# Hybrid block: SSD scan, latent attention, gated FFN, embedding gate

A Trainium2 kernel in Tile, and a series of changes to it. Each change is traced through the code, then its result is given.

The kernel computes one block over 512 tokens: a normalised input projection, a state-space scan and latent attention, a gated FFN in eleven chunks, and a gated embedding with a final norm. TensorE does most products as three F32R matmuls on high and low parts. ScalarE and VectorE make those parts and empty the PSUM banks. Most activations are `[P, 512]` tiles under the one tag `s` of `spool`, weights stream through the `raw`, `hi` and `lo` tags of `wpool` with three buffers each, and eight PSUM banks share one tag. Generators run by `drive` interleave the scan and the attention with projection work, and Tile derives every semaphore and slot wait from the order in which the code writes and reads tiles.

## The inputs

The reference program's inputs, by name, type and shape:

~~~text
x: float32 [1, 512, 2048]
p: float32 [1, 1, 512, 256]
positions: int32 [1, 512]
mix_norm_w: float32 [1, 2048]
w_in: float32 [1, 2048, 3408]
conv_w: float32 [1, 4, 1536]
conv_b: float32 [1, 1536]
dt_bias: float32 [1, 16]
a_log: float32 [1, 16]
d_skip: float32 [1, 16]
ssd_norm_w: float32 [1, 1024]
q_a_norm_w: float32 [1, 512]
w_q_b: float32 [1, 512, 1536]
kv_a_norm_w: float32 [1, 256]
w_kv_b: float32 [1, 256, 2048]
w_out: float32 [1, 2048, 2048]
ffn_norm_w: float32 [1, 2048]
w_ffn_up: float32 [1, 2048, 11264]
ffn_conv_w: float32 [1, 3, 11264]
ffn_conv_b: float32 [1, 11264]
w_ffn_down: float32 [1, 5632, 2048]
ple_norm_w: float32 [1, 2048]
w_ple_gate: float32 [1, 2048, 2048]
b_ple_gate: float32 [1, 2048]
w_ple_proj: float32 [1, 256, 2048]
ple_post_norm_w: float32 [1, 2048]
final_norm_w: float32 [2048]
~~~

## The kernel

This version passes the check below.

~~~python
import math
from contextlib import ExitStack
import concourse.bass as bass
import concourse.tile as tile
from concourse import mybir
from concourse._compat import with_exitstack
F32 = mybir.dt.float32
F32R = mybir.dt.float32r
I32 = mybir.dt.int32
AF = mybir.ActivationFunctionType
ALU = mybir.AluOpType
AX = mybir.AxisListType
P = 128
S = 512
NT = S // P
DM = 2048
KT = DM // P
D_SSM = 1024
NH = 16
HD = 64
CH = 64
NST = 128
QR = 512
KVR = 256
MH = 8
NOPE = 128
ROPE = 64
VD = 128
DFF = 5632
PLE = 256
EPS = 1e-6
SCALE = 1.0 / math.sqrt(NOPE + ROPE)
BIG = 3.0e38
PI = 3.1415925
RND = 12582912.0
INV710 = 0.0014084508238220826
D710 = 6.0288706728107443e-05
INV2PI = 0.15915494309189535
C2A = 6.28125
C2B = 0.0019350051879882812
C2C = 3.019915981956753e-07
_LAYOUT = [
    ("ident", 128), ("mixg", 16), ("ones", 128), ("mhalf", 4),
    ("strict", 128), ("tri", 128), ("minmask", 128), ("freq", 1), ("sgn", 1),
    ("ffng", 16), ("pleg", 16), ("qag", 4), ("kvag", 2), ("ssdg", 8),
    ("convw", 48), ("convb", 12), ("dskip", 8), ("dtb", 1), ("alog", 1),
    ("fcw", 264), ("fcb", 88),
]
_OFF = {}
_o = 0
for _n, _w in _LAYOUT:
    _OFF[_n] = (_o, _w)
    _o += _w
NCONST = _o
NEARLY = 128 + 16 + 128 + 4
@with_exitstack
def block_kernel(ctx, tc, ins, out, dbg=None, stop=None):
    nc = tc.nc
    PS = bass.MemoryType.PSUM
    x, p, positions, consts = ins["x"], ins["p"], ins["positions"], ins["consts"]
    w_in, w_q_b, w_kv_b, w_out = ins["w_in"], ins["w_q_b"], ins["w_kv_b"], ins["w_out"]
    w_up, w_down = ins["w_ffn_up"], ins["w_ffn_down"]
    w_gate, w_proj = ins["w_ple_gate"], ins["w_ple_proj"]
    cpool = ctx.enter_context(tc.tile_pool(name="cpool", bufs=1))
    small = ctx.enter_context(tc.tile_pool(name="small", bufs=1))
    wpool = ctx.enter_context(tc.tile_pool(name="wpool", bufs=1))
    spool = ctx.enter_context(tc.tile_pool(name="spool", bufs=57))
    dpool = ctx.enter_context(tc.tile_pool(name="dpool", bufs=1, space=bass.MemoryType.DRAM))
    psum = ctx.enter_context(tc.tile_pool(name="psum", bufs=8, space=PS))
    cnt = [0]
    def nm(s):
        cnt[0] += 1
        return f"{s}_{cnt[0]}"
    def slot(name, dt=F32):
        return spool.tile([P, 512], dt, tag="s", name=nm(name))
    def bank(name):
        return psum.tile([P, 512], F32, tag="ps", name=nm(name))
    def tiny(name, w=4, bufs=6):
        return small.tile([P, w], F32, tag=f"t{w}_{bufs}", name=nm(name), bufs=bufs)
    def D(name, ap):
        if dbg is not None:
            dbg(nc, name, ap)
    cst = cpool.tile([P, NCONST], F32, name="cst")
    nc.scalar.dma_start(cst[:, :NEARLY], consts[:, :NEARLY])
    def C(name, a=0, b=None):
        o, w = _OFF[name]
        return cst[:, o + a:o + (w if b is None else b)]
    ident = C("ident")
    ones = C("ones")
    onesr = cpool.tile([P, P], F32R, name="onesr")
    nc.vector.tensor_copy(onesr, ones)
    def shaped(t, shape):
        if len(shape) == 2:
            return t[:, :shape[0] * shape[1]].rearrange("p (a b) -> p a b", a=shape[0])
        return t[:, :shape[0]]
    def wload(src, shape):
        raw = wpool.tile([P, 1024], F32, tag="raw", name=nm("raw"), bufs=3)
        v = shaped(raw, shape)
        nc.sync.dma_start(v, src)
        return v
    def wparts(shape):
        hi = wpool.tile([P, 1024], F32R, tag="hi", name=nm("whi"), bufs=3)
        lo = wpool.tile([P, 1024], F32R, tag="lo", name=nm("wlo"), bufs=3)
        return shaped(hi, shape), shaped(lo, shape)
    def wsplit(src, shape):
        raw = wload(src, shape)
        hi, lo = wparts(shape)
        nc.scalar.copy(hi, raw)
        nc.vector.tensor_tensor(lo, raw, hi.bitcast(F32), ALU.subtract)
        return hi, lo
    def wunit(w, k0, nk, c0, ncol):
        return wsplit(w[k0 * P:(k0 + nk) * P, c0:c0 + ncol].rearrange("(k p) c -> p k c", p=P),
                      (nk, ncol))
    class Stream:
        def __init__(self, specs):
            self.specs, self.i = specs, 0
            self.nxt = wunit(*specs[0])
        def get(self):
            cur = self.nxt
            self.i += 1
            self.nxt = wunit(*self.specs[self.i]) if self.i < len(self.specs) else None
            return cur
    def acc3(ps, a, b, first, last):
        nc.tensor.matmul(ps, a[0], b[0], start=first, stop=False)
        nc.tensor.matmul(ps, a[0], b[1], start=False, stop=False)
        nc.tensor.matmul(ps, a[1], b[0], start=False, stop=last)
    def cols(w, k, m):
        return w[0][:, k, m * P:(m + 1) * P], w[1][:, k, m * P:(m + 1) * P]
    def split(src, name, new=None):
        hi = (new or slot)(name + "h", F32R)
        lo = (new or slot)(name + "l", F32R)
        nc.scalar.copy(hi, src)
        nc.vector.tensor_tensor(lo, src, hi.bitcast(F32), ALU.subtract)
        return hi, lo
    def split_gain(src, g, name):
        hi = slot(name + "h", F32R)
        lo = slot(name + "l", F32R)
        nc.scalar.activation(hi, src, AF.Copy, scale=g)
        nc.vector.scalar_tensor_tensor(lo, src, g, hi.bitcast(F32), ALU.mult, ALU.subtract)
        return hi, lo
    class SumSq:
        def __init__(self, name):
            self.name, self.n, self.acc = name, 0, None
        def add(self, src):
            sq = slot(self.name + "sq")
            nc.scalar.activation(sq, src, AF.Square)
            if self.n == 0:
                self.acc = sq
            else:
                nc.gpsimd.tensor_tensor(self.acc, self.acc, sq, ALU.add)
            self.n += 1
        def tok(self, dim):
            ps = bank(self.name + "ss")
            for t in range(NT):
                nc.tensor.matmul(ps[:, t:t + 1], self.acc[:, t * P:(t + 1) * P], ones[:, 0:1],
                                 start=True, stop=True)
            ms = tiny("ms")
            nc.vector.tensor_scalar(ms, ps[:, :NT], 1.0 / dim, EPS, ALU.mult, ALU.add)
            self.rt = tiny("rt")
            nc.gpsimd.tensor_tensor(self.rt, ms, C("mhalf"), ALU.pow)
            return self.rt
        def diag(self):
            hi = small.tile([P, NT], F32R, tag="rth", name=nm("rth"), bufs=2)
            lo = tiny("rtl")
            nc.vector.tensor_copy(hi, self.rt)
            nc.vector.tensor_tensor(lo, self.rt, hi.bitcast(F32), ALU.subtract)
            self.dg = []
            for v in (hi.bitcast(F32), lo):
                d = slot("dg", F32R)
                nc.vector.tensor_tensor(d.rearrange("p (t q) -> p t q", t=NT),
                                        ident.unsqueeze(1).to_broadcast([P, NT, P]),
                                        v.unsqueeze(2).to_broadcast([P, NT, P]), ALU.mult)
                self.dg.append(d)
        def bcast(self):
            pb = bank(self.name + "bc")
            for i in range(2):
                nc.tensor.matmul(pb, onesr, self.dg[i], start=i == 0, stop=i == 1)
            rb = slot(self.name + "rb")
            nc.scalar.copy(rb, pb)
            return rb
    def drive(main, filler):
        debt = 0.0
        for wait in main:
            debt += wait
            while debt > 0.0 and filler is not None:
                d = next(filler, None)
                if d is None:
                    filler = None
                else:
                    debt -= d
    xd = dpool.tile([KT, P, S], F32, name="xd")
    ph1 = ctx.enter_context(ExitStack())
    ext = ph1.enter_context(tc.tile_pool(name="ext1", bufs=1))
    def eslot(name, dt=F32):
        return ext.tile([P, 512], dt, tag="e", name=nm(name), bufs=8)
    xg = []
    n0 = SumSq("n0")
    idle = slot("idle", mybir.dt.bfloat16)
    nc.vector.memset(idle, 0.0)
    nc.scalar.activation(slot("idle")[:, :8], idle[:, :8], AF.Copy, scale=0.0)
    pwarm = bank("warm")
    for _ in range(8):
        nc.tensor.matmul(pwarm, idle[:, :P], idle, start=True, stop=True)
    psA = [bank(f"pa{m}") for m in range(7)]
    wA = []
    xr = [None]
    def prep_x(kt):
        if kt == 0:
            xr[0] = shaped(wpool.tile([P, 1024], F32, tag="raw", name=nm("raw"), bufs=3), (NT, 256))
            for i in range(2):
                nc.sync.dma_start(xr[0][:, :, i * P:(i + 1) * P],
                                  x[:, i * P:(i + 1) * P].rearrange("(t p) f -> p t f", p=P))
        elif kt % 2 == 0:
            xr[0] = wload(x[:, kt * P:(kt + 2) * P].rearrange("(t p) f -> p t f", p=P), (NT, 256))
        pt = bank("xt")
        for t in range(NT):
            nc.tensor.transpose(pt[:, t * P:(t + 1) * P], xr[0][:, t, (kt % 2) * P:(kt % 2 + 1) * P], ident)
        xg.append(split_gain(pt, C("mixg", kt, kt + 1), "xg"))
        xt = slot("xt")
        nc.vector.tensor_copy(xt, pt)
        nc.gpsimd.dma_start(xd[kt], xt)
        n0.add(xt)
    def prep_w(kt):
        raw = wload(w_in[kt * P:(kt + 1) * P, 2560:3408], (848,))
        hi, lo = wparts((848,))
        for a, b, o in (((0, 256, 16), (256, 832, 16)) if kt == 0 else ((0, 832, 16),)) + ((832, 848, -832),):
            nc.scalar.copy(hi[:, a:b], raw[:, a + o:b + o])
            nc.vector.tensor_tensor(lo[:, a:b], raw[:, a + o:b + o], hi[:, a:b].bitcast(F32), ALU.subtract)
        wA.append((hi, lo))
    lead = 3
    nx = nw = 0
    for kt in range(KT):
        while nx < min(KT, kt + 1 + min(lead, kt + 1)):
            prep_x(nx)
            nx += 1
        while nw < min(KT, kt + 2):
            prep_w(nw)
            nw += 1
        if kt == 3:
            nc.sync.dma_start(cst[:, NEARLY:], consts[:, NEARLY:])
        if kt == KT - 1:
            n0.tok(DM)
            n0.diag()
        hi, lo = wA[kt]
        for m in range(7):
            if kt == KT - 1 and m == 5:
                rb0 = n0.bcast()
            c0, c1 = m * P, min(848, (m + 1) * P)
            acc3(psA[m][:c1 - c0], (hi[:, c0:c1], lo[:, c0:c1]), xg[kt], kt == 0, kt == KT - 1)
    order = [4, 5, 0, 1, 2, 3] + [-4, -3, -2, -1]
    st = Stream([(w_in, u * 4, 4, 1024 + g * 256, 256) for g in order for u in range(4)])
    nq, nk = SumSq("nq"), SumSq("nk")
    qa, kva = [], []
    for m in range(6):
        t = slot("qa")
        nc.vector.tensor_tensor(t, psA[m], rb0, ALU.mult)
        (qa if m < 4 else kva).append(t)
        (nq if m < 4 else nk).add(t)
    kd = slot("kd")
    nc.vector.tensor_tensor(kd[:80], psA[6][:80], rb0[:80], ALU.mult)
    D("qa", qa[0])
    D("kd", kd[:80])
    def softplus_dt():
        dta = slot("dta")
        nc.gpsimd.memset(dta[:64], 0.0)
        xb = slot("xb")
        nc.vector.tensor_copy(xb[:16], kd[64:80])
        nc.vector.tensor_scalar(xb[:16], xb[:16], C("dtb")[:16], None, ALU.add)
        ax = slot("ax")
        nc.vector.scalar_tensor_tensor(ax[:16], xb[:16], -1.0, xb[:16], ALU.mult, ALU.max)
        ex = slot("ex")
        nc.scalar.activation(ex[:16], ax[:16], AF.Exp, scale=-1.0)
        ea = tiny("ea", 1)
        nc.scalar.activation(ea[:16], C("alog")[:16], AF.Exp)
        den = slot("den")
        nc.vector.tensor_scalar(den[:16], ex[:16], 2.0, None, ALU.add)
        nc.vector.reciprocal(den[:16], den[:16])
        nc.vector.tensor_tensor(ex[:16], ex[:16], den[:16], ALU.mult)
        nc.vector.tensor_tensor(den[:16], ex[:16], ex[:16], ALU.mult)
        pl = ax
        nc.vector.tensor_scalar(pl[:16], den[:16], 1.0 / 17, None, ALU.mult)
        for c in (15, 13, 11, 9, 7, 5, 3):
            nc.vector.scalar_tensor_tensor(pl[:16], pl[:16], 1.0 / c, den[:16], ALU.add, ALU.mult)
        nc.vector.scalar_tensor_tensor(pl[:16], pl[:16], 1.0, ex[:16], ALU.add, ALU.mult)
        nc.vector.tensor_scalar(xb[:16], xb[:16], 0.0, None, ALU.max)
        nc.vector.scalar_tensor_tensor(dta[:16], pl[:16], 2.0, xb[:16], ALU.mult, ALU.add)
        nc.vector.tensor_scalar(dta[32:48], dta[:16], ea[:16], -1.0, ALU.mult, ALU.mult)
        D("dta", dta[:64])
        return dta
    dta = softplus_dt()
    xs = ext.tile([P, 8, S], F32, tag="big", name="xs", bufs=1)
    bc = {}
    zt = [None] * 8
    conv_done = set()
    def conv_x(j, ps):
        u = slot("u")
        nc.vector.tensor_tensor(u, ps, rb0, ALU.mult)
        o = slot("cv")
        cw = C("convw", j * 4, j * 4 + 4)
        nc.scalar.activation(o, u, AF.Identity, scale=cw[:, 3:4], bias=C("convb", j, j + 1))
        for d in (1, 2, 3):
            nc.vector.scalar_tensor_tensor(o[:, d:], u[:, :S - d], cw[:, 3 - d:4 - d], o[:, d:],
                                           ALU.mult, ALU.add)
        if j < 8:
            dst = xs[:, j]
        else:
            dst = slot("bc")
            bc[j - 8] = dst
        nc.scalar.activation(dst, o, AF.Silu)
        conv_done.add(j)
    def in_proj_rest():
        for g in order:
            ps = [bank("pd"), bank("pd")]
            for u in range(4):
                w = st.get()
                for m in range(2):
                    for k in range(4):
                        acc3(ps[m], cols(w, k, m), xg[u * 4 + k], u == 0 and k == 0, u == 3 and k == 3)
                if u == 3:
                    for m in range(2):
                        if g >= 0:
                            conv_x(g * 2 + m, ps[m])
                        else:
                            j = (g + 4) * 2 + m
                            zt[j] = slot("z")
                            nc.vector.tensor_tensor(zt[j], ps[m], rb0, ALU.mult)
                yield 5.2
    def rope_tables():
        posi = slot("posi", I32)
        nc.sync.dma_start(posi, positions[0:1, :].to_broadcast([P, S]))
        ang = slot("ang")
        nc.vector.tensor_copy(ang, posi)
        nc.vector.tensor_scalar(ang, ang, C("freq"), None, ALU.mult)
        q1 = slot("q1")
        nc.vector.tensor_scalar(q1, ang, INV710, RND, ALU.mult, ALU.add)
        nc.vector.tensor_scalar(q1, q1, RND, None, ALU.subtract)
        q1h = slot("q1h", F32R)
        nc.vector.tensor_copy(q1h, q1)
        q1l = slot("q1l")
        nc.vector.tensor_tensor(q1l, q1, q1h.bitcast(F32), ALU.subtract)
        nc.vector.scalar_tensor_tensor(ang, q1h.bitcast(F32), -710.0, ang, ALU.mult, ALU.add)
        nc.vector.scalar_tensor_tensor(ang, q1l, -710.0, ang, ALU.mult, ALU.add)
        nc.vector.tensor_scalar(q1, q1, D710, None, ALU.mult)
        q3 = slot("q3")
        nc.vector.tensor_tensor(q3, ang, q1, ALU.add)
        nc.vector.tensor_scalar(q3, q3, INV2PI, RND, ALU.mult, ALU.add)
        nc.vector.tensor_scalar(q3, q3, RND, None, ALU.subtract)
        for cc in (C2A, C2B, C2C):
            nc.vector.scalar_tensor_tensor(ang, q3, -cc, ang, ALU.mult, ALU.add)
        nc.vector.tensor_tensor(ang, ang, q1, ALU.add)
        nc.vector.tensor_scalar(ang, ang, PI, -PI, ALU.min, ALU.max)
        sint, cost = slot("sint"), slot("cost")
        nc.scalar.activation(sint, ang, AF.Sin)
        nc.scalar.activation(cost, ang, AF.Sin, scale=0.5)
        nc.vector.tensor_tensor(cost, cost, cost, ALU.mult)
        nc.vector.tensor_scalar(cost, cost, -2.0, 1.0, ALU.mult, ALU.add)
        nc.vector.tensor_scalar(sint, sint, C("sgn"), None, ALU.mult)
        return sint, cost
    def rotate(dst, src, rows, co, si):
        tmp = slot("rt")
        for b0 in range(0, rows, 64):
            nc.vector.tensor_tensor(tmp[b0:b0 + 32], src[b0 + 32:b0 + 64], si[b0 + 32:b0 + 64], ALU.mult)
            nc.vector.tensor_tensor(tmp[b0 + 32:b0 + 64], src[b0:b0 + 32], si[b0:b0 + 32], ALU.mult)
        nc.vector.tensor_tensor(dst[:rows], src[:rows], co[:rows], ALU.mult)
        nc.vector.tensor_tensor(dst[:rows], dst[:rows], tmp[:rows], ALU.add)
    A = {}
    def mla_prep():
        yield 15.0
        nq.tok(QR)
        A["rk_t"] = nk.tok(KVR)
        yield 5.0
        nq.diag()
        nk.diag()
        yield 3.0
        A["rq"] = nq.bcast()
        A["rk"] = nk.bcast()
        yield 2.0
        sint, cost = rope_tables()
        yield 15.0
        kr = slot("kr")
        rotate(kr, kd, 64, cost, sint)
        nc.vector.tensor_copy(kr[64:128], kr[:64])
        A["kr"] = kr
        A["krh"], A["krl"] = split(kr, "kr")
        D("kr", kr)
        A["cosq"], A["sinq"] = slot("cosq"), slot("sinq")
        nc.vector.tensor_tensor(A["cosq"], cost, A["rq"], ALU.mult)
        nc.vector.tensor_tensor(A["sinq"], sint, A["rq"], ALU.mult)
        yield 7.0
    def mla_split():
        A["kg"] = [split_gain(kva[j], C("kvag", j, j + 1), "kg") for j in range(2)]
        yield 0.0
        A["qg"] = [split_gain(qa[j], C("qag", j, j + 1), "qg") for j in range(4)]
        yield 3.0
    dense = in_proj_rest()
    drive(mla_prep(), dense)
    while not conv_done.issuperset((8, 9, 10, 11, 0, 1, 2, 3)):
        next(dense)
    D("xs", xs[:, 0])
    D("b0", bc[0])
    dtt = small.tile([P, 4, 64], F32, name="dtt")
    cda = small.tile([P, 8, 16], F32, name="cda")
    dtt = small.tile([P, NT, 64], F32, name="dtt")
    cda = small.tile([P, NT, 16], F32, name="cda")
    adh = small.tile([P, NT, 16], F32R, name="adh")
    adl = small.tile([P, NT, 16], F32, name="adl")
    strictr = cpool.tile([P, P], F32R, name="strictr")
    def ssd_setup():
        yield 5.0
        pdt = bank("pdt")
        for q in range(NT):
            nc.tensor.transpose(pdt[:, q * 64:(q + 1) * 64], dta[:64, q * P:(q + 1) * P], ident[:64, :64])
        nc.vector.tensor_copy(dtt, pdt[:, :256].rearrange("p (q c) -> p q c", q=NT))
        nc.vector.tensor_copy(adh, dtt[:, :, 32:48])
        nc.vector.tensor_tensor(adl, dtt[:, :, 32:48], adh.bitcast(F32), ALU.subtract)
        nc.vector.tensor_copy(strictr, C("strict"))
        yield 3.0
        pcd = bank("pcd")
        for q in range(1, NT - 1):
            nc.tensor.matmul(pcd[:, q * 16:(q + 1) * 16], ones, dtt[:, q, 32:48], start=True, stop=True)
        nc.scalar.activation(cda[:, 1:NT - 1], pcd[:, 16:(NT - 1) * 16].rearrange("p (c h) -> p c h", h=16), AF.Exp)
    def h3(t, h=8):
        return t.rearrange("p (h d) -> p h d", h=h)
    def ssd_group(g):
        G = {}
        cb_, cc_ = bc[g], bc[2 + g]
        hst = [None]
        hs = slice(g * 8, g * 8 + 8)
        def seg_a(q):
            cs = slice(q * P, (q + 1) * P)
            v = G[q] = {}
            if q > 0:
                ab = v["ab"] = eslot("ab")
                nc.gpsimd.tensor_copy(h3(ab), dtt[:, q, 32 + g * 8:40 + g * 8].unsqueeze(2).to_broadcast([P, 8, HD]))
            v["rh"] = []
            for hh in range(2):
                for i, part in enumerate((adh.bitcast(F32), adl)):
                    t = eslot("rh", F32R)
                    h0 = g * 8 + hh * 4
                    eng = nc.vector if i == 0 else nc.gpsimd
                    eng.tensor_tensor(h3(t, 4), part[:, q, h0:h0 + 4].unsqueeze(2).to_broadcast([P, 4, P]),
                                      C("tri").unsqueeze(1).to_broadcast([P, 4, P]), ALU.mult)
                    v["rh"].append(t)
            px = bank("px")
            for j in range(4):
                nc.tensor.transpose(px[:, j * P:(j + 1) * P], xs[:, g * 4 + j, cs], ident)
            pb = bank("pb")
            nc.tensor.transpose(pb[:, :P], cb_[:, cs], ident)
            nc.tensor.matmul(pb[:, P:2 * P], cb_[:, cs], cc_[:, cs], start=True, stop=True)
            xdt = v["xdt"] = slot("xdt")
            nc.vector.tensor_tensor(h3(xdt), h3(px), dtt[:, q, hs].unsqueeze(2).to_broadcast([P, 8, HD]), ALU.mult)
            bt = v["bt"] = small.tile([P, P], F32, tag="bt", name=nm("bt"), bufs=2)
            nc.scalar.copy(bt, pb[:, :P])
            cbm = v["cbm"] = small.tile([P, P], F32, tag="cbm", name=nm("cbm"), bufs=2)
            nc.vector.tensor_tensor(cbm, pb[:, P:2 * P], C("tri"), ALU.mult)
        def seg_b(q):
            v = G[q]
            v["el"] = []
            if q < NT - 1:
                xdd = v["xdd"] = slot("xdd")
            for hh in range(2):
                pg = bank("pg")
                for i in range(2):
                    nc.tensor.matmul(pg, strictr, v["rh"][hh * 2 + i], start=i == 0, stop=i == 1)
                el = slot("el")
                nc.scalar.activation(el, pg, AF.Exp)
                if q < NT - 1:
                    hc = slice(hh * 256, hh * 256 + 256)
                    nc.vector.tensor_tensor(h3(xdd[:, hc], 4), h3(v["xdt"][:, hc], 4),
                                            h3(el, 4)[:, :, P - 1:P].to_broadcast([P, 4, HD]), ALU.mult)
                nc.vector.tensor_tensor(h3(el, 4), h3(el, 4), v["cbm"].unsqueeze(1).to_broadcast([P, 4, P]),
                                        ALU.mult)
                v["el"].append(el)
            if q > 0:
                pe = bank("pe")
                for j in range(4):
                    nc.tensor.matmul(pe[:, j * P:(j + 1) * P], v["ab"][:, j * P:(j + 1) * P], C("tri"),
                                     start=True, stop=True)
                ec = v["ec"] = slot("ec")
                nc.scalar.activation(ec, pe, AF.Exp)
        def seg_c(q):
            v = G[q]
            if q > 0:
                po = v["po"] = bank("po")
                for j in range(4):
                    nc.tensor.matmul(po[:, j * P:(j + 1) * P], hst[0][:, j * P:(j + 1) * P],
                                     cc_[:, q * P:(q + 1) * P], start=True, stop=True)
            if q < NT - 1:
                hn = slot("hst")
                if q > 0:
                    nc.vector.tensor_tensor(h3(hn), h3(hst[0]), cda[:, q, hs].unsqueeze(2).to_broadcast([P, 8, HD]),
                                            ALU.mult)
                pst = bank("pst")
                nc.tensor.matmul(pst, v["bt"], v["xdd"], start=True, stop=True)
                if q > 0:
                    nc.vector.tensor_tensor(hn, pst, hn, ALU.add)
                else:
                    nc.scalar.copy(hn, pst)
                hst[0] = hn
            py = v["py"] = bank("py")
            for h in range(8):
                nc.tensor.matmul(py[(h % 2) * 64:(h % 2) * 64 + 64, (h // 2) * P:(h // 2 + 1) * P],
                                 v["xdt"][:, h * HD:(h + 1) * HD], v["el"][h // 4][:, (h % 4) * P:(h % 4 + 1) * P],
                                 start=True, stop=True)
            xv = xs[:, g * 4:g * 4 + 4, q * P:(q + 1) * P]
            nc.gpsimd.tensor_tensor(xv, xv, C("dskip", g * 4, g * 4 + 4).unsqueeze(2).to_broadcast([P, 4, P]),
                                    ALU.mult)
            if q > 0:
                yt = slot("yt")
                nc.vector.tensor_tensor(yt, v["po"], v["ec"], ALU.mult)
                nc.vector.tensor_tensor(yt, py, yt, ALU.add)
                nc.gpsimd.tensor_tensor(xv, xv, h3(yt, 4), ALU.add)
            else:
                nc.vector.tensor_tensor(xv, h3(py, 4), xv, ALU.add)
            del G[q]
        seg_a(0)
        yield 4.0
        seg_b(0)
        yield 3.0
        for q in range(NT):
            if q < NT - 1:
                seg_a(q + 1)
            yield 4.0
            seg_c(q)
            if q < NT - 1:
                yield 1.5
                seg_b(q + 1)
                yield 3.0
    y_parts = {}
    def gate_norm(g):
        ny = SumSq("ny")
        js = range(g * 4, g * 4 + 4)
        for j in js:
            nc.scalar.activation(zt[j], zt[j], AF.Silu)
        for j in js:
            nc.vector.tensor_tensor(zt[j], zt[j], xs[:, j], ALU.mult)
            ny.add(zt[j])
        yield 2.0
        ny.tok(512)
        ny.diag()
        yield 4.0
        rb = ny.bcast()
        for j in js:
            nc.vector.tensor_tensor(zt[j], zt[j], rb, ALU.mult)
            y_parts[j] = split_gain(zt[j], C("ssdg", j, j + 1), "ys")
        yield 4.0
    drive(ssd_setup(), dense)
    for g in range(2):
        while not conv_done.issuperset(range(g * 4, g * 4 + 4)):
            next(dense)
        drive(ssd_group(g), dense)
    while zt[3] is None:
        next(dense)
    drive(gate_norm(0), dense)
    drive(mla_split(), dense)
    for _ in dense:
        pass
    D("y", xs[:, 0])
    D("y7", xs[:, 7])
    rq, rk, rk_t, kg, kr, krh, krl, cosq, sinq, qg = [
        A[n] for n in ("rq", "rk", "rk_t", "kg", "kr", "krh", "krl", "cosq", "sinq", "qg")]
    ym = [None]
    def mla_weights(hp):
        wq = []
        for u in range(2):
            raw = wload(w_q_b[u * 256:(u + 1) * 256, hp * 384:(hp + 1) * 384]
                        .rearrange("(k p) c -> p k c", p=P), (2, 384))
            hi, lo = wparts((2, 384))
            for a, b, w, o in ((0, 256, 128, 0), (256, 384, 64, 128)):
                for k in range(2):
                    rv = raw[:, k].rearrange("p (h c) -> p h c", h=2)[:, :, o:o + w]
                    hv = hi[:, k, a:b].rearrange("p (h c) -> p h c", h=2)
                    lv = lo[:, k, a:b].rearrange("p (h c) -> p h c", h=2)
                    nc.scalar.copy(hv, rv)
                    nc.vector.tensor_tensor(lv, rv, hv.bitcast(F32), ALU.subtract)
            wq.append((hi, lo))
        return wq
    def mla_pair(hp):
        qn, kn, kf, qf, qst = [], [], [], [], []
        wkv = wunit(w_kv_b, 0, 2, hp * 512, 512)
        for m in range(2):
            ps = bank("pk")
            for kt in range(2):
                acc3(ps, cols(wkv, kt, 2 * m), kg[kt], kt == 0, kt == 1)
            t = slot("kf")
            nc.vector.tensor_tensor(t, ps, rk, ALU.mult)
            kf.append(t)
            kn.append(split(t, "kn"))
        wq = mla_weights(hp)
        for m in range(3):
            ps = bank("pq")
            for kt in range(4):
                acc3(ps, cols(wq[kt // 2], kt % 2, m), qg[kt], kt == 0, kt == 3)
            t = slot("qf")
            if m < 2:
                nc.vector.tensor_tensor(t, ps, rq, ALU.mult)
            else:
                rotate(t, ps, 128, cosq, sinq)
            qf.append(t)
            if m < 2:
                qn.append(split(t, "qn"))
                continue
            for i in range(2):
                r, o = slice(i * 64, i * 64 + 64), slice(64 - i * 64, 128 - i * 64)
                st_ = slot("qs", F32R)
                nc.scalar.copy(st_[r], t[r])
                nc.vector.tensor_tensor(st_[o], t[r], st_[r].bitcast(F32), ALU.subtract)
                qst.append(st_)
        wv = [t.rearrange("p k (h c) -> p k h c", h=2)[:, :, :, P:] for t in wkv]
        vh, vl = eslot("vh", F32R), eslot("vl", F32R)
        v2 = eslot("v2", F32R)
        vf = eslot("vf")
        vp = []
        for t in range(NT):
            ps = bank("pv")[:, :256]
            for kt in range(2):
                acc3(ps, (kg[kt][0][:, t * P:(t + 1) * P], kg[kt][1][:, t * P:(t + 1) * P]),
                     (wv[0][:, kt], wv[1][:, kt]), kt == 0, kt == 1)
            rkt = rk_t[:, t:t + 1]
            if t < 3:
                hi, lo = (vh[:, t * 256:(t + 1) * 256], vl[:, t * 256:(t + 1) * 256]) if t < 2 \
                    else (v2[:, :256], v2[:, 256:])
                nc.scalar.activation(hi, ps, AF.Copy, scale=rkt)
                nc.vector.scalar_tensor_tensor(lo, ps, rkt, hi.bitcast(F32), ALU.mult, ALU.subtract)
                vp.append((hi, lo))
            else:
                nc.scalar.activation(vf[:, :256], ps, AF.Copy, scale=rkt)
                vp.append(vf[:, :256])
        if hp == 0:
            D("qn", qf[0])
            D("qr", qf[2])
            D("kn", kf[0])
            D("v3", vp[3])
        yield 5.0
        prob = {}
        def scores(i):
            rr = slice(i * 64, i * 64 + 64)
            for qb in range(NT):
                qs = slice(qb * P, (qb + 1) * P)
                n = (qb + 1) * P
                ps = bank("psc")
                if qb == 0:
                    nc.tensor.matmul(ps[:, :n], qf[i][:, qs], kf[i][:, :n], start=True, stop=False)
                    nc.tensor.matmul(ps[:, :n], qf[2][rr, qs], kr[rr, :n], start=False, stop=True)
                else:
                    acc3(ps[:, :n], (qn[i][0][:, qs], qn[i][1][:, qs]),
                         (kn[i][0][:, :n], kn[i][1][:, :n]), True, False)
                    nc.tensor.matmul(ps[:, :n], qst[i][:, qs], krh[:, :n], start=False, stop=False)
                    nc.tensor.matmul(ps[:, :n], qst[i][rr, qs], krl[rr, :n], start=False, stop=True)
                nc.vector.tensor_tensor(ps[:, qb * P:n], ps[:, qb * P:n], C("minmask"), ALU.min)
                mx = tiny("mx", 1, 8)
                nc.vector.reduce_max(mx, ps[:, :n], AX.X)
                nc.vector.tensor_scalar(mx, mx, -SCALE, None, ALU.mult)
                pr = slot("pr")
                sm = tiny("sm", 1, 8)
                nc.scalar.activation(pr[:, :n], ps[:, :n], AF.Exp, scale=SCALE, bias=mx, accum_out=sm)
                rs = tiny("rs", 1, 8)
                nc.vector.reciprocal(rs, sm)
                nc.vector.tensor_scalar(pr[:, :n], pr[:, :n], rs, None, ALU.mult)
                prob[i, qb] = pr
        pt_parts = {}
        def transposes(i):
            for kb in range(NT):
                pt = bank("pt")
                for qb in range(kb, NT):
                    nc.tensor.transpose(pt[:, qb * P:(qb + 1) * P], prob[i, qb][:, kb * P:(kb + 1) * P], ident)
                cs = slice(kb * P, S)
                if kb < 3:
                    ph, pl = slot("ph", F32R), slot("pl", F32R)
                    nc.scalar.copy(ph[:, cs], pt[:, cs])
                    nc.vector.tensor_tensor(pl[:, cs], pt[:, cs], ph[:, cs].bitcast(F32), ALU.subtract)
                    pt_parts[i, kb] = (ph, pl)
                else:
                    pf = small.tile([P, P], F32, tag="pf", name=nm("pf"), bufs=2)
                    nc.scalar.copy(pf, pt[:, cs])
                    pt_parts[i, kb] = pf
        def values(i):
            pv = bank("po")
            hc = slice(i * P, (i + 1) * P)
            for kb in range(NT):
                cs = slice(kb * P, S)
                pp = pt_parts[i, kb]
                if kb < 3:
                    acc3(pv[:, cs], (vp[kb][0][:, hc], vp[kb][1][:, hc]), (pp[0][:, cs], pp[1][:, cs]),
                         kb == 0, False)
                else:
                    nc.tensor.matmul(pv[:, cs], vp[kb][:, hc], pp, start=False, stop=True)
            j = hp * 2 + i
            if j == 0:
                ym[0] = ext.tile([P, 8, S], F32R, tag="big", name="ymh", bufs=1)
            hi, lo = ym[0][:, j], slot("ymlo", F32R)
            nc.scalar.copy(hi, pv)
            nc.vector.tensor_tensor(lo, pv, hi.bitcast(F32), ALU.subtract)
            y_parts[8 + j] = (hi, lo)
        scores(0)
        yield 5.0
        scores(1)
        yield 2.0
        transposes(0)
        yield 4.0 if hp else 10.0
        values(0)
        transposes(1)
        yield 6.0
        values(1)
    xT = [None] * KT
    def w_out_gen(half, st, done):
        for cu in range(8):
            ps = [bank("pw"), bank("pw")]
            for u in range(2):
                w = st.get()
                for m in range(2):
                    for k in range(4):
                        acc3(ps[m], cols(w, k, m), y_parts[half * 8 + u * 4 + k], u == 0 and k == 0,
                             u == 1 and k == 3)
                if u == 1:
                    for m in range(2):
                        j = cu * 2 + m
                        if xT[j] is None:
                            xT[j] = slot("xT")
                            nc.sync.dma_start(xT[j], xd[j])
                        nc.vector.tensor_tensor(xT[j], ps[m], xT[j], ALU.add)
                        done(j)
                yield 5.2
    def w_out_specs(half):
        return [(w_out, half * 8 + u * 4, 4, cu * 256, 256) for cu in range(8) for u in range(2)]
    pnd = dpool.tile([NT, 4, P, 512], F32, name="pnd")
    prs = small.tile([P, NT], F32, name="prs")
    def proj_gen():
        praw = wload(p.rearrange("(t p) f -> p t f", p=P), (NT, 256))
        pp = []
        for k in range(2):
            pt = bank("ppt")
            for t in range(NT):
                nc.tensor.transpose(pt[:, t * P:(t + 1) * P], praw[:, t, k * P:(k + 1) * P], ident)
            pp.append(split(pt, "pT"))
        yield 1.7
        pss = small.tile([P, NT, 4], F32, name="pss")
        for nb in range(4):
            w = wunit(w_proj, 0, 2, nb * 512, 512)
            for t in range(NT):
                ts = slice(t * P, (t + 1) * P)
                ps = bank("pp")
                for k in range(2):
                    acc3(ps, (pp[k][0][:, ts], pp[k][1][:, ts]), (w[0][:, k], w[1][:, k]), k == 0, k == 1)
                pr = slot("prj")
                nc.scalar.copy(pr, ps)
                nc.gpsimd.dma_start(pnd[t, nb], pr)
                nc.scalar.activation(pr, ps, AF.Square, accum_out=pss[:, t, nb:nb + 1])
            yield 5.2
        ms = tiny("ms")
        nc.vector.reduce_sum(ms, pss, AX.X)
        nc.vector.tensor_scalar(ms, ms, 1.0 / DM, EPS, ALU.mult, ALU.add)
        nc.gpsimd.tensor_tensor(prs, ms, C("mhalf"), ALU.pow)
    def chain(*gens):
        for g in gens:
            yield from g
    def mla():
        for hp in range(4):
            yield from mla_pair(hp)
    main = mla()
    gn = gate_norm(1)
    next(gn)
    next(main)
    next(gn)
    next(main)
    next(gn)
    fill = chain(w_out_gen(0, Stream(w_out_specs(0)), lambda j: None), proj_gen())
    drive(main, fill)
    for _ in fill:
        pass
    n1 = SumSq("n1")
    xg = [None] * KT
    def renorm(j, gname, nsum):
        xg[j] = split_gain(xT[j], C(gname, j, j + 1), "xg")
        nsum.add(xT[j])
    NCK = DFF // 512
    def up_specs(c):
        return [(w_up, u * 4, 4, part * DFF + c * 512 + h * 256, 256)
                for h in range(2) for part in range(2) for u in range(4)]
    def down_specs(c):
        return [(w_down, c * 4, 4, cu * 256, 256) for cu in range(8)]
    specs = w_out_specs(1) + up_specs(0)
    for c in range(NCK):
        specs += (up_specs(c + 1) if c + 1 < NCK else []) + down_specs(c)
    specs += [(w_gate, u * 2, 2, nb * 512, 512) for nb in range(4) for u in range(8)]
    st = Stream(specs)
    for _ in w_out_gen(1, st, lambda j: renorm(j, "ffng", n1)):
        pass
    D("x1", xT[5])
    ph1.close()
    ph2 = ctx.enter_context(ExitStack())
    ext2 = ph2.enter_context(tc.tile_pool(name="ext2", bufs=1))
    def fslot(name, dt=F32):
        return ext2.tile([P, 512], dt, tag="f", name=nm(name), bufs=16)
    rbf = [None]
    def ffn_conv(t, ps):
        u = fslot("u")
        nc.vector.tensor_tensor(u, ps, rbf[0], ALU.mult)
        o = fslot("o")
        cw = C("fcw", t * 3, t * 3 + 3)
        nc.scalar.activation(o, u, AF.Identity, scale=cw[:, 2:3], bias=C("fcb", t, t + 1))
        for d in (1, 2):
            nc.vector.scalar_tensor_tensor(o[:, d:], u[:, :S - d], cw[:, 2 - d:3 - d], o[:, d:],
                                           ALU.mult, ALU.add)
        return o
    def ffn_up(c):
        gp = []
        for h in range(2):
            pss = []
            for part in range(2):
                ps = [bank("pu"), bank("pu")]
                for u in range(4):
                    w = st.get()
                    for m in range(2):
                        for k in range(4):
                            acc3(ps[m], cols(w, k, m), xg[u * 4 + k], u == 0 and k == 0, u == 3 and k == 3)
                    if c == 0 and h == 0 and part == 1:
                        if u == 0:
                            n1.tok(DM)
                            n1.diag()
                        elif u == 1:
                            rbf[0] = n1.bcast()
                pss.append(ps)
            for m in range(2):
                t = c * 4 + h * 2 + m
                a = ffn_conv(t, pss[0][m])
                b = ffn_conv(44 + t, pss[1][m])
                nc.scalar.activation(a, a, AF.Silu)
                nc.vector.tensor_tensor(a, a, b, ALU.mult)
                gp.append(split(a, "g"))
                if t == 0:
                    D("g0", a)
        return gp
    n2 = SumSq("n2")
    def ffn_down(c, gp, last):
        for cu in range(8):
            w = st.get()
            for m in range(2):
                j = cu * 2 + m
                ps = bank("pn")
                for k in range(4):
                    acc3(ps, cols(w, k, m), gp[k], k == 0, k == 3)
                nc.vector.tensor_tensor(xT[j], ps, xT[j], ALU.add)
                if last:
                    renorm(j, "pleg", n2)
    gp = ffn_up(0)
    for c in range(NCK):
        gn = ffn_up(c + 1) if c + 1 < NCK else None
        ffn_down(c, gp, c == NCK - 1)
        gp = gn
    D("x2", xT[5])
    ph2.close()
    ext3 = ctx.enter_context(tc.tile_pool(name="ext3", bufs=1))
    bcs = []
    for name in ("ple_post_norm_w", "b_ple_gate", "final_norm_w"):
        b = ext3.tile([P, DM], F32, name=name)
        nc.sync.dma_start(b, ins[name][0:1, :].to_broadcast([P, DM]))
        bcs.append(b)
    pwb, bgb, fwb = bcs
    fss = small.tile([P, NT, 4], F32, name="fss")
    fms = small.tile([P, NT], F32, name="fms")
    xk, pn = {}, {}
    def x_back(nb, t):
        px = bank("pxt")
        for j in range(4):
            nc.tensor.transpose(px[:, j * P:(j + 1) * P], xT[nb * 4 + j][:, t * P:(t + 1) * P], ident)
        xk[t, nb] = slot("xk")
        nc.scalar.copy(xk[t, nb], px)
    def embed(nb, t):
        cs = slice(nb * 512, (nb + 1) * 512)
        pn[t, nb] = slot("pn")
        nc.sync.dma_start(pn[t, nb], pnd[t, nb])
        nc.vector.scalar_tensor_tensor(pn[t, nb], pn[t, nb], prs[:, t:t + 1], pwb[:, cs], ALU.mult, ALU.mult)
    rt2 = [None]
    gts = {}
    def gate_a(t, nb, ps):
        gt = gts[t, nb] = ext3.tile([P, 512], F32, tag="gt", name=nm("gt"), bufs=4)
        nc.vector.scalar_tensor_tensor(gt, ps, rt2[0][:, t:t + 1], bgb[:, nb * 512:(nb + 1) * 512],
                                       ALU.mult, ALU.add)
        nc.scalar.activation(gt, gt, AF.Sigmoid)
    def gate_b(t, nb):
        cs = slice(nb * 512, (nb + 1) * 512)
        gt, o = gts[t, nb], pn[t, nb]
        nc.vector.tensor_tensor(o, gt, o, ALU.mult)
        nc.vector.tensor_tensor(o, xk[t, nb], o, ALU.add)
        nc.scalar.activation(gt, o, AF.Square, accum_out=fss[:, t, nb:nb + 1])
        if nb < 3:
            nc.gpsimd.tensor_tensor(o, o, fwb[:, cs], ALU.mult)
        if nb == 2:
            nc.vector.reduce_sum(fms[:, t:t + 1], fss[:, t, :3], AX.X)
            nc.vector.tensor_scalar(fms[:, t:t + 1], fms[:, t:t + 1], 1.0 / DM, EPS, ALU.mult, ALU.add)
    frs = {}
    def final_a(t):
        ms = tiny("fm", 1, 4)
        nc.vector.tensor_scalar(ms, fss[:, t, 3:4], 1.0 / DM, fms[:, t:t + 1], ALU.mult, ALU.add)
        frs[t] = tiny("fr", 1, 4)
        nc.gpsimd.tensor_tensor(frs[t], ms, C("mhalf", 0, 1), ALU.pow)
    def final_b(t, nb):
        cs = slice(nb * 512, (nb + 1) * 512)
        o, fr = pn[t, nb], frs[t]
        if nb == 3:
            nc.vector.scalar_tensor_tensor(o, o, fr, fwb[:, cs], ALU.mult, ALU.mult)
        elif nb == 2 and t == NT - 1:
            nc.vector.tensor_scalar(o, o, fr, None, ALU.mult)
        else:
            nc.scalar.activation(o, o, AF.Copy, scale=fr)
        (nc.scalar if nb == 1 and t == NT - 1 else nc.sync).dma_start(out[t * P:(t + 1) * P, cs], o)
    def gate_mm(ps, t, w, kt):
        ts = slice(t * P, (t + 1) * P)
        acc3(ps, (xg[kt][0][:, ts], xg[kt][1][:, ts]), (w[0][:, kt % 2], w[1][:, kt % 2]),
             kt == 0, kt == KT - 1)
    for nb in range(4):
        ps = [bank("pg") for _ in range(NT)]
        late = 3 if nb == 3 else 0
        for u in range(8 - late):
            w = st.get()
            for k in range(2):
                for t in range(NT):
                    gate_mm(ps[t], t, w, u * 2 + k)
            if nb == 0 and u >= 1 and u <= 4:
                for t in range(NT):
                    x_back(u - 1, t)
            if nb == 0 and u == 5:
                rt2[0] = n2.tok(DM)
            if u == 4:
                for t in range(NT):
                    embed(nb, t)
        if late:
            ws = [st.get() for _ in range(late)]
            with tc.manual_schedule():
                for t in range(NT):
                    for i, w in enumerate(ws):
                        for k in range(2):
                            gate_mm(ps[t], t, w, (8 - late + i) * 2 + k)
                    gate_a(t, nb, ps[t])
                    if t > 0:
                        for i in (3, 0, 1):
                            final_b(t - 1, i)
                    gate_b(t, nb)
                    if t > 0:
                        final_b(t - 1, 2)
                    final_a(t)
                for i in (2, 0, 1, 3):
                    final_b(NT - 1, i)
        else:
            for t in range(NT):
                gate_a(t, nb, ps[t])
            for t in range(NT):
                gate_b(t, nb)
_INV_FREQ = [
    1.0, 0.7498942017555237, 0.5623413324356079, 0.4216965138912201,
    0.3162277638912201, 0.23713737726211548, 0.17782793939113617, 0.1333521455526352,
    0.10000000149011612, 0.0749894231557846, 0.05623413249850273, 0.04216964915394783,
    0.03162277489900589, 0.023713737726211548, 0.017782794311642647, 0.013335213996469975,
    0.009999999776482582, 0.007498942315578461, 0.005623413249850273, 0.0042169648222625256,
    0.003162277629598975, 0.0023713738191872835, 0.0017782794311642647, 0.0013335214462131262,
    0.0010000000474974513, 0.0007498941849917173, 0.000562341301701963, 0.0004216965171508491,
    0.0003162277571391314, 0.00023713737027719617, 0.00017782794020604342, 0.0001333521504420787,
]
_W = ["w_in", "w_q_b", "w_kv_b", "w_out", "w_ffn_up", "w_ffn_down", "w_ple_gate", "w_ple_proj"]
def _arrays(inputs):
    import numpy as np
    a = {k: np.ascontiguousarray(v) for k, v in inputs.items()}
    f = np.float32
    def cols(v):
        return v.reshape(-1, P).T
    def pad(v):
        o = np.zeros((P, v.shape[1]), f)
        o[:v.shape[0]] = v
        return o
    i, j = np.arange(P)[:, None], np.arange(P)[None, :]
    fr = np.array(_INV_FREQ, f)
    parts = {
        "ident": np.eye(P, dtype=f),
        "ones": np.ones((P, P), f),
        "mhalf": np.full((P, 4), -0.5, f),
        "strict": (i > j).astype(f),
        "tri": (i <= j).astype(f),
        "minmask": np.where((i < CH) & (j >= CH), -BIG, BIG).astype(f),
        "freq": np.tile(fr, 4)[:, None],
        "sgn": np.where((np.arange(P) % 64) < 32, 1.0, -1.0).astype(f)[:, None],
        "mixg": cols(a["mix_norm_w"]), "ffng": cols(a["ffn_norm_w"]), "pleg": cols(a["ple_norm_w"]),
        "qag": cols(a["q_a_norm_w"]), "kvag": cols(a["kv_a_norm_w"]), "ssdg": cols(a["ssd_norm_w"]),
        "convw": a["conv_w"].reshape(4, 12, P).transpose(2, 1, 0).reshape(P, 48),
        "convb": cols(a["conv_b"]),
        "dskip": np.repeat(a["d_skip"].reshape(8, 2), HD, axis=1).T,
        "dtb": pad(a["dt_bias"].reshape(16, 1)), "alog": pad(a["a_log"].reshape(16, 1)),
        "fcw": a["ffn_conv_w"].reshape(3, 88, P).transpose(2, 1, 0).reshape(P, 264),
        "fcb": cols(a["ffn_conv_b"]),
    }
    d = {"consts": np.ascontiguousarray(np.concatenate([parts[n] for n, _ in _LAYOUT], axis=1))}
    d["x"] = a["x"].reshape(S, DM)
    d["p"] = a["p"].reshape(S, PLE)
    d["positions"] = a["positions"].reshape(1, S)
    for k in _W:
        d[k] = a[k].reshape(a[k].shape[1:])
    d["b_ple_gate"] = a["b_ple_gate"].reshape(1, DM)
    d["ple_post_norm_w"] = a["ple_post_norm_w"].reshape(1, DM)
    d["final_norm_w"] = a["final_norm_w"].reshape(1, DM)
    return d
def kernel(**inputs):
    import numpy as _np
    import concourse.bacc as _bacc
    import concourse.tile as _tile
    from concourse import mybir as _mybir
    from concourse.bass_utils import run_bass_kernel_spmd as _run
    nc = _bacc.Bacc("TRN2", target_bir_lowering=False, num_devices=1)
    arrays, aps = {}, {}
    for name, a in _arrays(inputs).items():
        arrays[f"in_{name}_dram"] = a
        aps[name] = nc.dram_tensor(f"in_{name}_dram", a.shape, _mybir.dt.from_np(a.dtype),
                                   kind="ExternalInput").ap()
    out = nc.dram_tensor("out_0_dram", (S, DM), F32, kind="ExternalOutput").ap()
    with _tile.TileContext(nc) as tc:
        block_kernel(tc, aps, out)
    r = _run(nc, [arrays], core_ids=[0])
    return r.results[0]["out_0_dram"].reshape(1, S, DM)
~~~

## The check

Each version is built for the chip and then run in the instruction-level simulator with its race detector on. The run must end, and the outputs must be finite and agree with the reference within bounds. A version can fail by a data race (a PSUM bank conflict among them), a semaphore race, a deadlock, NaN or inf, wrong values, a read of memory that it has not written, or a refusal by the build. The simulator fills memory that was never written with NaN and refuses most reads of bytes that still belong to an earlier tile. Tile gives a tile its slot at its first write; tiles of one tag take their slots in the order in which the code first writes them, while other ready work may be reordered; a deadlock over slots is found when the kernel is built.

## Change 1, to the kernel above

~~~diff
--- before.py
+++ after.py
@@ -64,7 +64,7 @@
     cpool = ctx.enter_context(tc.tile_pool(name="cpool", bufs=1))
     small = ctx.enter_context(tc.tile_pool(name="small", bufs=1))
     wpool = ctx.enter_context(tc.tile_pool(name="wpool", bufs=1))
-    spool = ctx.enter_context(tc.tile_pool(name="spool", bufs=57))
+    spool = ctx.enter_context(tc.tile_pool(name="spool", bufs=55))
     dpool = ctx.enter_context(tc.tile_pool(name="dpool", bufs=1, space=bass.MemoryType.DRAM))
     psum = ctx.enter_context(tc.tile_pool(name="psum", bufs=8, space=PS))
     cnt = [0]
~~~

The change lowers the slot count of `spool` from 57 to 55. Two things are to be checked: whether the tiles held together by `mla_pair` and the `w_out_gen` filler leave every later first write a slot that can come free, and whether `xT`, `xg`, `rbf[0]` and the `gp` of one `ffn_up` call fit in the slots together until `ffn_down` reads them.

In `mla_pair` the `kf`, `kn`, `qf`, `qn` and `qst` tiles are read last by the `psc` matmuls, `pr` by the transposes into `pt`, and `ph` and `pl` by the `po` matmuls. `y_parts` are read last by the `pw` matmuls of `w_out_gen`. These readers write PSUM banks, not tag `s`. Of this stage's tiles only the 16 `xT` are still held in the FFN.

There `xT` holds 16 slots, `xg` 32 and `rbf[0]` one, 49 together. `ffn_up(0)` splits four results into eight parts, but 55 − 49 leaves six slots: three pairs. The fourth pair's `hi`, first written by `nc.scalar.copy(hi, src)`, waits.

Each of the 16 groups of `ffn_down(0)` reads `gp[3]` at `k == 3`, so none finishes, and eight banks and three `hi` buffers keep the last group from running. The first three pairs stay held. `xg` and `rbf[0]` serve chunks 2 to 10, whose weights `specs` puts behind `down_specs(0)`, and `xT` takes later sums. No slot comes free: the wait is a circle.

Verdict: it deadlocks.

Result: the version deadlocked.

~~~text
DeadlockException: Deadlock detected!
Tile gh_1349_6451 (needed by I-6453, InstTensorCopy from kernel.py::132) is waiting for a slot of tag 's' of pool 'spool' (bufs=55); all of that tag's slots are held by gh_1303_6153, gh_1309_6171, gh_1343_6433, gl_1304_6154, gl_1310_6172, gl_1344_6434, n1rb_1292_6077, xT_1040_4802, xT_1041_4805, xT_1091_4995, xT_1092_4998, xT_699_3384, xT_700_3387, xT_722_3495, xT_723_3498, xT_792_3798, xT_793_3801, xT_846_3997, xT_847_4000, xT_916_4300, xT_917_4303, xT_970_4499, xT_971_4502, xgh_1158_5309, xgh_1161_5316, xgh_1172_5386, xgh_1175_5394, xgh_1186_5464, xgh_1189_5472, xgh_1200_5542, xgh_1203_5550, [cut]
[cut]
~~~

## Change 2, to the kernel above

~~~diff
--- before.py
+++ after.py
@@ -64,7 +64,7 @@
     cpool = ctx.enter_context(tc.tile_pool(name="cpool", bufs=1))
     small = ctx.enter_context(tc.tile_pool(name="small", bufs=1))
     wpool = ctx.enter_context(tc.tile_pool(name="wpool", bufs=1))
-    spool = ctx.enter_context(tc.tile_pool(name="spool", bufs=57))
+    spool = ctx.enter_context(tc.tile_pool(name="spool", bufs=54))
     dpool = ctx.enter_context(tc.tile_pool(name="dpool", bufs=1, space=bass.MemoryType.DRAM))
     psum = ctx.enter_context(tc.tile_pool(name="psum", bufs=8, space=PS))
     cnt = [0]
~~~

The change lowers the slot count of `spool` from 57 to 54. Two things are to be checked: whether `xT`, `xg`, `rbf[0]` and one chunk's `gp` parts can all hold slots until `ffn_down` has read them, and whether the tiles live while `in_proj_rest` runs beside `mla_prep` and `ssd_group` leave each next first write a slot that can come free.

In the FFN, `xT` takes 16 slots, `xg` 32, `rbf[0]` one and a chunk's `gp` eight. `ffn_down` reads all eight parts in every group, so 57 must be live together against 54. That is a circle too, but the scan's tiles come earlier in the order of first writes, so theirs is met first.

During `ssd_group(0)`, `xg` holds 32 slots, `rb0` one, `qa` and `kva` six, `bc` four, and `rq`, `rk`, `kr`, `krh`, `krl`, `cosq` and `sinq` seven: 50. At `seg_b(1)` the state from `seg_c(0)`, `xdt`, `xdd` and the first `el` make 54. The second `el` waits for a slot.

`xdd` needs that `el` for its second half before `pst` can read it, and `py` needs both `el` tiles with `xdt`. The old state is read for a new `hn`, which comes behind `el`. Five groups of `order` still read `xg`; their `u` and `zt` tiles also come behind, so ten `pd` banks would be needed of eight. The other tiles serve later stages. Nothing is released. Later `pg` banks come behind that `pst` bank, so the `ab` and `rh` tiles of `seg_a(2)` and `seg_a(3)`, ten in all, also overfill the eight buffers of tag `e`.

Verdict: it deadlocks.

Result: the version deadlocked.

~~~text
DeadlockException: Deadlock detected!
Tile rh_376_1980 (needed by I-1981, InstTensorTensor from kernel.py::441) is waiting for a slot of tag 'e' of pool 'ext1' (bufs=8); all of that tag's slots are held by ab_345_1844, ab_373_1974, rh_346_1846, rh_347_1848, rh_348_1850, rh_349_1852, rh_374_1976, rh_375_1978.
[cut]
~~~

## Change 3, to the kernel above

~~~diff
--- before.py
+++ after.py
@@ -64,7 +64,7 @@
     cpool = ctx.enter_context(tc.tile_pool(name="cpool", bufs=1))
     small = ctx.enter_context(tc.tile_pool(name="small", bufs=1))
     wpool = ctx.enter_context(tc.tile_pool(name="wpool", bufs=1))
-    spool = ctx.enter_context(tc.tile_pool(name="spool", bufs=57))
+    spool = ctx.enter_context(tc.tile_pool(name="spool", bufs=64))
     dpool = ctx.enter_context(tc.tile_pool(name="dpool", bufs=1, space=bass.MemoryType.DRAM))
     psum = ctx.enter_context(tc.tile_pool(name="psum", bufs=8, space=PS))
     cnt = [0]
~~~

The change raises the slot count of `spool` from 57 to 64, each slot being a `[P, 512]` tile of four-byte elements. Two things are to be checked: whether the first writes under tag `s` keep an order in which each waits only on tiles that can be released, and whether `spool` fits in a partition beside `cpool`, `small`, `wpool` and whichever of `ext1`, `ext2` and `ext3` is open.

`bufs` alters no instruction, and tag `s` has its tiles first written in the code's order. With 64 slots a first write waits until at most 63 earlier tiles are unreleased; the printed kernel, which has no circle, waits until at most 56 are. The larger count takes waits away and adds none, so no circle can arise.

The counts agree. In `ssd_group(0)` 50 tiles stay, and the state, `xdt`, `xdd`, two `el` and `ec` make 56. In the FFN `xT`, `xg`, `rbf[0]` and one chunk's `gp` make 16 + 32 + 1 + 8 = 57, so `ffn_down` has all its operands and can release them.

For the bytes, `spool` takes 64 × 2,048 = 131,072. `wpool` has nine buffers of 4,096, 36,864; `cpool` takes 5,568 and `small` at most 6,144. `ext1`, `ext2` and `ext3` take 32,768 each, and `ph1.close()` and `ph2.close()` leave one open at a time. The sum is at most 212,416. The Trainium skill, "SBUF — State Buffer", gives 224 KiB less 16 KiB of scratch, about 208 KiB, so a few hundred bytes remain.

Verdict: it passes the check.

Result: the version passed the check.

## Change 4, to the kernel above

~~~diff
--- before.py
+++ after.py
@@ -64,7 +64,7 @@
     cpool = ctx.enter_context(tc.tile_pool(name="cpool", bufs=1))
     small = ctx.enter_context(tc.tile_pool(name="small", bufs=1))
     wpool = ctx.enter_context(tc.tile_pool(name="wpool", bufs=1))
-    spool = ctx.enter_context(tc.tile_pool(name="spool", bufs=57))
+    spool = ctx.enter_context(tc.tile_pool(name="spool", bufs=56))
     dpool = ctx.enter_context(tc.tile_pool(name="dpool", bufs=1, space=bass.MemoryType.DRAM))
     psum = ctx.enter_context(tc.tile_pool(name="psum", bufs=8, space=PS))
     cnt = [0]
~~~

The change lowers the slot count of `spool` from 57 to 56. Two things are to be checked: whether the slots suffice for `xT`, `xg`, `rbf[0]` and all of one chunk's `gp` parts to be live together before `ffn_down` reads them, and whether the slots suffice for `y_parts`, `xT` and the tiles of `mla_pair` while `w_out_gen` runs as filler.

After `w_out_gen(1, ...)` the slots of `s` hold 16 `xT` and 32 `xg` parts, and `n1.bcast()` adds `rbf[0]`: 49. `ffn_up(0)` then splits four results, `hi` before `lo`, which asks for eight more. Only 56 − 49 = 7 are left. The fourth pair's `hi` takes the last, and its `lo`, first written by the `ALU.subtract` in `split`, waits.

All 16 groups of `ffn_down(0)` read `gp[3]`, and `acc3` needs its `lo` as `b[1]`. No group can finish, so each that starts keeps its bank, and three units keep the three `hi` buffers. The group at `cu == 7` never runs, so the seven `gp` parts stay. `xg` and `rbf[0]` are wanted by chunks whose weights come behind `down_specs(0)`, and `xT` by every later sum. The missing `lo` waits on releases that wait on it.

At the second place, `y_parts` and `mla_pair`'s score and value operands are read last by matmuls into banks, which take no `s` slot. Only `xT` is still held in the FFN, and it is counted above.

Verdict: it deadlocks.

Result: the version deadlocked.

~~~text
DeadlockException: Deadlock detected!
Tile gl_1350_6452 (needed by I-6454, InstTensorTensor from kernel.py::133) is waiting for a slot of tag 's' of pool 'spool' (bufs=56); all of that tag's slots are held by gh_1303_6153, gh_1309_6171, gh_1343_6433, gh_1349_6451, gl_1304_6154, gl_1310_6172, gl_1344_6434, n1rb_1292_6077, xT_1040_4802, xT_1041_4805, xT_1091_4995, xT_1092_4998, xT_699_3384, xT_700_3387, xT_722_3495, xT_723_3498, xT_792_3798, xT_793_3801, xT_846_3997, xT_847_4000, xT_916_4300, xT_917_4303, xT_970_4499, xT_971_4502, xgh_1158_5309, xgh_1161_5316, xgh_1172_5386, xgh_1175_5394, xgh_1186_5464, xgh_1189_5472, xgh_1200_5542 [cut]
[cut]
~~~

## Change 5, to the kernel above

~~~diff
--- before.py
+++ after.py
@@ -52,7 +52,7 @@
     _OFF[_n] = (_o, _w)
     _o += _w
 NCONST = _o
-NEARLY = 128 + 16 + 128 + 4
+NEARLY = 128 + 16 + 4
 @with_exitstack
 def block_kernel(ctx, tc, ins, out, dbg=None, stop=None):
     nc = tc.nc
@@ -71,8 +71,8 @@
     def nm(s):
         cnt[0] += 1
         return f"{s}_{cnt[0]}"
-    def slot(name, dt=F32):
-        return spool.tile([P, 512], dt, tag="s", name=nm(name))
+    def slot(name, dt=F32, shape=(512,)):
+        return spool.tile([P, *shape], dt, tag="s", name=nm(name))
     def bank(name):
         return psum.tile([P, 512], F32, tag="ps", name=nm(name))
     def tiny(name, w=4, bufs=6):
~~~

The change lowers `NEARLY`, the column where the two loads of `cst` divide, from 276 to 148, and gives `slot` a `shape` parameter whose default keeps the old shape. Two things are to be checked: whether all the `ones` columns that the copy into `onesr` reads are written before that copy, and whether the `mhalf` columns are loaded before `n0.tok` reads them.

`_LAYOUT` puts `ident` in columns 0 to 127, `mixg` in 128 to 143, `ones` in 144 to 271 and `mhalf` in 272 to 275. With `NEARLY` at 148, `nc.scalar.dma_start(cst[:, :NEARLY], consts[:, :NEARLY])` writes columns 0 to 147, so only four of the 128 columns of `ones` are loaded. The next use is `nc.vector.tensor_copy(onesr, ones)`, which reads all 128. The other load, `cst[:, NEARLY:]`, stands under `if kt == 3`, after that copy in the code, so Tile makes it wait for the read and not the read for it. The copy therefore takes 124 columns of `cst` that nothing has written.

The `mhalf` columns come with the load at `kt == 3`, and `n0.tok(DM)` is called at `kt == KT - 1`, which is 15, so Tile orders that read after the load and the place holds. The `shape` parameter of `slot` keeps `[P, 512]` for every call. The fault is the copy into `onesr`: on a chip, too, `bcast` would multiply by stale columns.

Verdict: it reads memory that it has not written, or goes out of bounds.

Result: the version read memory that it had not written, or went out of bounds.

~~~text
RuntimeError: Attempt to read data for sbuf tensor cst_72 (id: 6) accessed memory that's partially uninitialized
~~~
